# A change to a kernel

A Trainium2 kernel in Tile. Each change is traced through the code before it is run; then its result is given, and at the end why.

## The reference

~~~python
import jax, jax.numpy as jnp
from jax import lax
import numpy as np
D_MODEL = 2048
BATCH = 1
SEQ = 512
DEPTH = 1
GRID_W = 64
MIX_WIDTH = D_MODEL
CONV_WIDTH = MIX_WIDTH // 2
NA_HEADS = 16
NA_HEAD_DIM = (MIX_WIDTH - CONV_WIDTH) // NA_HEADS
NA_WIDTH = NA_HEADS * NA_HEAD_DIM
CONV_KERNEL = 31
WIN_ROWS_MAX = 8
WIN_COLS = 16
D_FF = 4 * D_MODEL
IN_COLS = 2 * CONV_WIDTH + 3 * NA_WIDTH
RMS_EPS = 1e-6
LN_EPS = 1e-5
NEG_INF = -1e30
kernel_name = "hybrid_conv_natten_encoder"
def rms_norm(x, g):
    xf = x.astype(jnp.float32)
    y = xf * lax.rsqrt(jnp.mean(xf * xf, axis=-1, keepdims=True) + RMS_EPS)
    return (y * g.astype(jnp.float32)).astype(x.dtype)
def layer_norm(x, g, b):
    xf = x.astype(jnp.float32)
    mu = jnp.mean(xf, axis=-1, keepdims=True)
    xc = xf - mu
    var = jnp.mean(xc * xc, axis=-1, keepdims=True)
    y = xc * lax.rsqrt(var + LN_EPS) * g.astype(jnp.float32) + b.astype(jnp.float32)
    return y.astype(x.dtype)
def conformer_conv_group(a, gate, w_dw, b_dw, ln_g, ln_b):
    u = a * jax.nn.sigmoid(gate)
    u = lax.conv_general_dilated(
        u, w_dw[:, None, :].astype(u.dtype),
        window_strides=(1,),
        padding=[(CONV_KERNEL // 2, CONV_KERNEL // 2)],
        dimension_numbers=("NWC", "WIO", "NWC"),
        feature_group_count=CONV_WIDTH,
    ) + b_dw.astype(u.dtype)
    return jax.nn.silu(layer_norm(u, ln_g, ln_b))
def neighbourhood_attention_group(q, k, v, rpb):
    B, T, _ = q.shape
    rows = T // GRID_W
    kr = min(WIN_ROWS_MAX, rows)
    r = np.arange(rows)
    c = np.arange(GRID_W)
    row_start = np.clip(r - kr // 2, 0, rows - kr)
    row_idx = row_start[:, None] + np.arange(kr)[None, :]
    col_start = np.clip(c - WIN_COLS // 2, 0, GRID_W - WIN_COLS)
    col_mask = (c[None, :] >= col_start[:, None]) & (c[None, :] < col_start[:, None] + WIN_COLS)
    dr = row_idx - r[:, None] + (WIN_ROWS_MAX - 1)
    dc = np.clip(c[None, :] - c[:, None], -(WIN_COLS - 1), WIN_COLS - 1) + (WIN_COLS - 1)
    bias = rpb[:, dr[:, None, :, None], dc[None, :, None, :]].astype(jnp.float32)
    def to_grid(t):
        return t.reshape(B, rows, GRID_W, NA_HEADS, NA_HEAD_DIM)
    qg, kg, vg = to_grid(q), to_grid(k), to_grid(v)
    k_rows = kg[:, row_idx]
    v_rows = vg[:, row_idx]
    s = jnp.einsum("brwhd,brkvhd->bhrwkv", qg, k_rows,
                   preferred_element_type=jnp.float32) * (NA_HEAD_DIM ** -0.5)
    s = jnp.where(col_mask[:, None, :], s + bias, NEG_INF)
    p = jax.nn.softmax(s.reshape(B, NA_HEADS, rows, GRID_W, kr * GRID_W), axis=-1)
    p = p.reshape(s.shape).astype(v.dtype)
    o = jnp.einsum("bhrwkv,brkvhd->brwhd", p, v_rows)
    return o.reshape(B, T, NA_WIDTH)
def setup_inputs(seed: int = 0) -> dict:
    key = jax.random.key(seed)
    ks = jax.random.split(key, 16)
    f32 = jnp.float32
    x = jax.random.normal(ks[0], (BATCH, SEQ, D_MODEL), f32)
    w_in = jax.random.normal(ks[1], (DEPTH, D_MODEL, IN_COLS), f32) * D_MODEL ** -0.5
    w_dw = jax.random.normal(ks[2], (DEPTH, CONV_KERNEL, CONV_WIDTH), f32) * CONV_KERNEL ** -0.5
    b_dw = jax.random.normal(ks[3], (DEPTH, CONV_WIDTH), f32) * 0.01
    conv_ln_g = 1.0 + 0.05 * jax.random.normal(ks[4], (DEPTH, CONV_WIDTH), f32)
    conv_ln_b = 0.01 * jax.random.normal(ks[5], (DEPTH, CONV_WIDTH), f32)
    rpb = 0.02 * jax.random.normal(ks[6], (DEPTH, NA_HEADS, 2 * WIN_ROWS_MAX - 1, 2 * WIN_COLS - 1), f32)
    w_out = jax.random.normal(ks[7], (DEPTH, MIX_WIDTH, D_MODEL), f32) * MIX_WIDTH ** -0.5
    w_up = jax.random.normal(ks[8], (DEPTH, D_MODEL, D_FF), f32) * D_MODEL ** -0.5
    w_down = jax.random.normal(ks[9], (DEPTH, D_FF, D_MODEL), f32) * D_FF ** -0.5
    pre_mix_g = 1.0 + 0.05 * jax.random.normal(ks[10], (DEPTH, D_MODEL), f32)
    post_mix_g = 1.0 + 0.05 * jax.random.normal(ks[11], (DEPTH, D_MODEL), f32)
    pre_mlp_g = 1.0 + 0.05 * jax.random.normal(ks[12], (DEPTH, D_MODEL), f32)
    post_mlp_g = 1.0 + 0.05 * jax.random.normal(ks[13], (DEPTH, D_MODEL), f32)
    return {"x": x, "w_in": w_in, "w_dw": w_dw, "b_dw": b_dw, "conv_ln_g": conv_ln_g,
            "conv_ln_b": conv_ln_b, "rpb": rpb, "w_out": w_out, "w_up": w_up, "w_down": w_down,
            "pre_mix_g": pre_mix_g, "post_mix_g": post_mix_g, "pre_mlp_g": pre_mlp_g,
            "post_mlp_g": post_mlp_g}
def reference(x, w_in, w_dw, b_dw, conv_ln_g, conv_ln_b, rpb, w_out, w_up, w_down,
              pre_mix_g, post_mix_g, pre_mlp_g, post_mlp_g):
    splits = [CONV_WIDTH, 2 * CONV_WIDTH, 2 * CONV_WIDTH + NA_WIDTH, 2 * CONV_WIDTH + 2 * NA_WIDTH]
    for l in range(DEPTH):
        h = rms_norm(x, pre_mix_g[l])
        proj = h @ w_in[l]
        a, gate, q, k, v = jnp.split(proj, splits, axis=-1)
        yc = conformer_conv_group(a, gate, w_dw[l], b_dw[l], conv_ln_g[l], conv_ln_b[l])
        ya = neighbourhood_attention_group(q, k, v, rpb[l])
        mix = jnp.concatenate([yc, ya], axis=-1) @ w_out[l]
        x = x + rms_norm(mix, post_mix_g[l])
        h = rms_norm(x, pre_mlp_g[l])
        f = jnp.square(jax.nn.relu(h @ w_up[l])) @ w_down[l]
        x = x + rms_norm(f, post_mlp_g[l])
    return x
_drawn_inputs = setup_inputs
def setup_inputs(seed=0):
    import zlib
    import numpy as np
    out = dict(_drawn_inputs(seed))
    spreads = {}
    factors = {'b_dw': 4.321, 'conv_ln_b': 7.182, 'rpb': 8.0}
    for name, (base, spread) in spreads.items():
        noise = np.random.default_rng([zlib.crc32(name.encode()), seed]).standard_normal(out[name].shape)
        drawn = base * np.exp(spread * noise) if base else spread * noise
        out[name] = __import__('jax').numpy.asarray(drawn.astype(out[name].dtype))
    for name, factor in factors.items():
        out[name] = (out[name] * factor).astype(out[name].dtype)
    return out
~~~

## The kernel

This version passes the check below. Parts that the changes do not touch are left out, as marked.

~~~python
from contextlib import ExitStack
import numpy as np
import concourse.bass as bass
import concourse.tile as tile
from concourse import mybir
from concourse._compat import with_exitstack
from concourse.masks import make_identity
F32 = mybir.dt.float32
F32R = mybir.dt.float32r
AF = mybir.ActivationFunctionType
ALU = mybir.AluOpType
AX = mybir.AxisListType
P = 128
T = 512
D = 2048
KT = D // P
F = 4 * D
CW = 1024
HEADS = 16
HD = 64
GW = 64
ROWS = T // GW
CK = 31
TAPPAD = CK // 2
WC = 16
RMS_EPS = 1e-6
LN_EPS = 1e-5
# ... lines 28 to 42 stand in the diff
    sb = ctx.enter_context(tc.tile_pool(name="sb", bufs=1))
    psp = ctx.enter_context(tc.tile_pool(name="ps", bufs=1, space=bass.MemoryType.PSUM))
    ctx.enter_context(tc.manual_schedule())
    Ah = sb.tile([P, KT, T], F32R, name="Ah")
    Al = sb.tile([P, KT, T], F32R, name="Al")
    M = sb.tile([P, 16, T], F32, name="M")
    S = sb.tile([P, 12, T], F32R, name="S")
    U = sb.tile([P, 2560], F32R, name="U")
    X = [sb.tile([P, D], F32, name=f"X{j}") for j in range(4)]
    G = sb.tile([P, D], F32, name="G")
    WR = [sb.tile([P, 1024], F32, name=f"WR{i}") for i in range(3)]
    WH = [sb.tile([P, 512], F32R, name=f"WH{i}") for i in range(4)]
    WL = [sb.tile([P, 512], F32R, name=f"WL{i}") for i in range(4)]
    PRM = sb.tile([P, PK], F32, name="PRM")
    ident = sb.tile([P, P], F32, name="ident")
    ones = sb.tile([P, 1], F32, name="ones")
    rb = sb.tile([P, T], F32, name="rb")
    junk = sb.tile([P, T], F32, name="junk")
    sm = sb.tile([P, 64], F32, name="sm")
    B = [psp.tile([P, 512], F32, name=f"B{i}") for i in range(8)]
    g1c = PRM[:, 0:16]
    g2c = PRM[:, 16:32]
    bdw = PRM[:, 32:40]
# ... lines 66 to 72 stand in the diff
    tmp = [X[0][:, 1344:1888], X[1][:, 1344:1888], X[3][:, 384:928], X[3][:, 928:1472]]
    up = [X[3][:, 1472:2016], G[:, 0:544], G[:, 544:1088], G[:, 1088:1632]]
    tl = [t[:, 0:T] for t in tmp]
    UH = [S[:, i, :] for i in range(8)]
    UL = [S[:, 8 + i, :] for i in range(4)] + [U[:, 512 * i:512 * i + 512] for i in range(4)]
    QH = [S[:, 0, :], S[:, 1, :]]
    QL = [S[:, 2, :], S[:, 3, :]]
    KH = [S[:, 4, :], S[:, 5, :]]
    KL = [S[:, 6, :], S[:, 7, :]]
    VH = [S[:, 8 + j // 2, 256 * (j % 2):256 * (j % 2) + 256] for j in range(4)]
    VL = [S[:, 10 + j // 2, 256 * (j % 2):256 * (j % 2) + 256] for j in range(4)]
    PTH = U[:, 0:1280]
    PTL = U[:, 1280:2560]
    f = lambda ap: ap.bitcast(F32)
    act = nc.scalar.activation
    V = nc.vector
    mm = nc.tensor.matmul
    clk = {"pe": 0.0, "dve": 0.0}
    def dv(c):
        clk["dve"] += c
# ... lines 93 to 132 stand in the diff
            if q["g"] is None:
                copy(h, raw)
                V.tensor_tensor(l, raw, f(h), ALU.subtract)
            else:
                copy(h, raw, q["g"])
                V.scalar_tensor_tensor(l, raw, q["g"], f(h), ALU.mult, ALU.subtract)
            dv(0.6 * q["w"] / 512)
            prepped[0] += 1
            if prepped[0] == len(pieces) or pieces[prepped[0]]["blk"] != q["blk"]:
                ensure_loaded(q["blk"] + 3)
    for kind, gi in SEQ:
# ... lines 144 to 158 stand in the diff
            k0 = 0
            if c == 0 and g == 0:
                steps.append(dict(kind="up0", c=c, g=g, k=3, p=fp, n=16, cost=10.4))
                k0 = 4
            for k in range(k0, 16):
                steps.append(dict(kind="up", c=c, g=g, k=k, p=fp + k, n=16, cost=2.6))
        for nb in range(4):
            last = c == NCH - 1 and nb == 3
            fp = add_pieces(8, 2, 512, res=([Ah[:, i, :] for i in range(8)], [Al[:, i, :] for i in range(8)]) if last else None)
            if last:
                for j in range(4):
                    steps.append(dict(kind="dseq", c=c, nb=nb, j=j, k=j, p=fp, n=4, cost=5.2))
            else:
                for k in range(8):
                    steps.append(dict(kind="down", c=c, nb=nb, k=k, p=fp + k, n=8, cost=2.6))
    nblk = blk
    assert tuple(wst.shape) == (nblk, P, 1024)
    vt = []
    t = 0.0
    for s in steps:
        vt.append(t)
        t += s["cost"] / 2.6
    vt.append(t)
    def at(v):
        i = 0
        while vt[i] < v - 1e-6:
            i += 1
        return i
    def first(kind, **kw):
        for i, s in enumerate(steps):
            if s["kind"] == kind and all(s[a] == b for a, b in kw.items()):
                return i
        raise KeyError(kind)
    bg_pe, bg = {}, {}
    def on_pe(v, fn):
        bg_pe.setdefault(at(v), []).append(fn)
    def on(v, fn):
        bg.setdefault(at(v), []).append(fn)
    def rstd(ss, n, scale, eps, col):
        v = sm[:, col + 4:col + 4 + n]
        s_ = sm[:, col + 8:col + 8 + n]
        r = sm[:, col:col + n]
        V.tensor_scalar(v, ss, scale, eps, ALU.mult, ALU.add)
        act(s_, v, AF.Sqrt)
        V.reciprocal(r, s_)
        V.tensor_tensor(s_, r, r, ALU.mult)
        V.tensor_tensor(s_, s_, v, ALU.mult)
        V.tensor_scalar(s_, s_, -0.5, 1.5, ALU.mult, ALU.add)
        V.tensor_tensor(r, r, s_, ALU.mult)
        dv(0.5)
        return r
    def bcast(r4, bank):
        for j in range(4):
            mm(B[bank][:, P * j:P * j + P], r4[:, j:j + 1].to_broadcast([P, P]), ident, start=True, stop=True)
    def colsum(src, bank):
        for j in range(4):
# ... lines 215 to 224 stand in the diff
        while a_done[0] <= min(k, KT - 1):
            i = a_done[0]
            copy(Ah[:, i, :], M[:, i, :], g1c[:, i:i + 1])
# ... lines 228 to 258 stand in the diff
    on(13, attn_setup)
    queue = []
    def grc(ap):
        return ap.rearrange("p (g r c) -> p g r c", g=8, r=8)
    def nat(ap):
        return ap.rearrange("p (r g c) -> p g r c", r=8, g=8)
    def evac_ag(gi):
        for i in range(4):
            V.tensor_tensor(tl[i], B[i], rb, ALU.mult)
            dv(0.6)
        for i in range(2):
            act(tl[2 + i], tl[2 + i], AF.Sigmoid)
        us = [up[2 * (gi % 2) + i] for i in range(2)]
        for i in range(2):
            nc.gpsimd.tensor_tensor(nat(us[i][:, TAPPAD:TAPPAD + T]), grc(tl[i]), grc(tl[2 + i]), ALU.mult)
        for d in range(CK):
            for i in range(2):
                j = 2 * gi + i
                src = us[i][:, d:d + T]
                if d == 0:
                    queue.append((0.35, lambda j=j, src=src: V.tensor_scalar(
                        M[:, j, :], src, wdw[:, j, 0:1], bdw[:, j:j + 1], ALU.mult, ALU.add)))
# ... lines 281 to 286 stand in the diff
        acc, sq = M[:, 14, :], M[:, 15, :]
        mub = up[0][:, 0:T]
# ... lines 289 to 298 stand in the diff
            else:
                t = rot[j % 3]
                act(t, M[:, j, :], AF.Square)
                nc.gpsimd.tensor_tensor(sq, sq, t, ALU.add)
        def center(j):
            V.tensor_tensor(M[:, j, :], M[:, j, :], mub, ALU.subtract)
            sqr(j)
        def fin(j):
# ... lines 307 to 327 stand in the diff
            dv(0.6)
        if gi < 3:
            split_qk()
    def split_qk():
        hs = QH + KH
        ls = QL + KL
        for i in range(4):
            copy(hs[i], tl[i])
            V.tensor_tensor(ls[i], tl[i], f(hs[i]), ALU.subtract)
# ... lines 337 to 350 stand in the diff
            V.scalar_tensor_tensor(VL[j], B[j][:, 0:256], r1[:, j:j + 1], f(VH[j]), ALU.mult, ALU.subtract)
            dv(0.4)
    def load_raw(h):
        nc.gpsimd.dma_start(RAW[h % 2], rawb[h])
    def make_comb(h):
        r = RAW[h % 2]
        win = bass.AP(tensor=r.tensor, offset=r.offset, ap=[list(r.ap[0]), [64, 3], [1, 256]])
        nc.gpsimd.tensor_tensor(comb.rearrange("p (a b) -> p a b", a=3), win,
                                mask.rearrange("p (a b) -> p a b", a=3), ALU.add)
    def windows(pp):
        return bass.AP(tensor=pp.tensor, offset=pp.offset + 64, ap=[list(pp.ap[0]), [320, 4], [1, 256]])
    def att_scores(h):
        hl = h % 4
        pr, o = hl // 2, 64 * (hl % 2)
        for half in range(2):
            bank = B[4 + half]
            for sl, b in enumerate(((1, 0), (3, 2))[half]):
                dst = bank[:, 256 * sl:256 * sl + 256]
                tq = slice(P * b, P * b + P)
                ks = slice(64 * START[b], 64 * START[b] + 256)
                qh, ql = QH[pr][o:o + 64, tq], QL[pr][o:o + 64, tq]
                kh, kl = KH[pr][o:o + 64, ks], KL[pr][o:o + 64, ks]
                mm(dst, qh, kh, start=True, stop=False, skip_group_check=True)
                mm(dst, qh, kl, start=False, stop=False, skip_group_check=True)
# ... lines 375 to 381 stand in the diff
                                   HD ** -0.5, comb[:, 256 * (1 - half):256 * (1 - half) + 512].rearrange("p (a b) -> p a b", a=2),
                                   ALU.mult, ALU.add)
# ... lines 384 to 401 stand in the diff
        clk["pe"] += 1.0
    def att_pt(h):
        for bank, o, n in ((6, 0, 512), (4, 512, 384), (5, 896, 384)):
            copy(PTH[:, o:o + n], B[bank][:, 0:n])
            V.tensor_tensor(PTL[:, o:o + n], B[bank][:, 0:n], f(PTH[:, o:o + n]), ALU.subtract)
        dv(1.6)
    def att_pv(h):
        pr = (h % 4) // 2
        vs = slice(P * pr, P * pr + P)
        lst = ((0, 0, 0, 256), (3, 256, 256, 256), (1, 512, 0, 384), (2, 896, 128, 384))
        first_ = True
        for kt, o, q0, n in lst:
            for a, b in ((VH, PTH), (VH, PTL), (VL, PTH)):
                mm(B[7][:, q0:q0 + n], a[kt][:, vs], b[:, o:o + n], start=first_,
                   stop=(kt == 2 and a is VL), skip_group_check=True)
                first_ = False
        clk["pe"] += 1.6
    def att_out(h):
        o = 64 * (h % 2)
        act(M[o:o + 64, 8 + h // 2, :], B[7][o:o + 64, :], AF.Copy)
# ... lines 422 to 433 stand in the diff
            on(max(v - 1, starts[h - 1] + 1 if h else 0), lambda h=h: make_comb(h))
            on_pe(v, lambda h=h: att_scores(h))
# ... lines 436 to 493 stand in the diff
    def oseq_post(j):
        act(junk, B[j], AF.Square, accum_out=ss[:, 4 * j + 3:4 * j + 4])
        V.tensor_tensor(M[:, 12 + j, :], B[j], G[:, 1536:2048], ALU.mult)
        if j in (1, 2):
            z_split(j - 1, (0, 1))
        r = tot_rstd(j, 20 if j % 2 else 32)
        add_scaled(j, r, (2, 3))
        for nb in (0, 1):
            xs = X[j][:, 512 * nb:512 * nb + 512]
            V.scalar_tensor_tensor(xs, M[:, 4 * nb + j, :], r, xs, ALU.mult, ALU.add)
        if j:
            z_split(j - 1, (2, 3) if j < 3 else range(4))
    def add_scaled(j, r, nbs):
        for nb in nbs:
            xs = X[j][:, 512 * nb:512 * nb + 512]
            copy(M[:, 4 * nb + j, :], M[:, 4 * nb + j, :], r)
            nc.gpsimd.tensor_tensor(xs, xs, M[:, 4 * nb + j, :], ALU.add)
    def z_transpose(j):
        for qd in range(4):
            for i in range(4):
                k = 4 * qd + i
                nc.tensor.transpose(B[4 + qd][:, P * i:P * i + P], X[j][:, P * k:P * k + P], ident)
        clk["pe"] += 1.6
    def z_split(j, qds):
        tk = slice(P * j, P * j + P)
        for qd in qds:
            src = B[4 + qd].rearrange("p (a b) -> p a b", a=4)
            hd = Ah[:, 4 * qd:4 * qd + 4, tk]
            copy(hd, src)
            V.tensor_tensor(Al[:, 4 * qd:4 * qd + 4, tk], src, f(hd), ALU.subtract)
    def x1_stat(j):
        act(M[:, j:16:4, :], X[j].rearrange("p (a b) -> p a b", a=4), AF.Square, accum_out=sm[:, j:j + 1])
    r2 = sm[:, 16:20]
    def r2_b():
        bcast(r2, 4)
        act(rb, B[4], AF.Copy)
    def evac_up(c, g):
        set_ = 4 * ((2 * c + g) % 2)
        for i in range(4):
            b = B[set_ + i]
            V.scalar_tensor_tensor(b, b, 0.0, rb, ALU.max, ALU.mult)
            act(b, b, AF.Square)
            copy(UH[4 * g + i], b)
            dv(0.6)
        for i in range(4):
            b = B[set_ + i]
            V.tensor_tensor(UL[4 * g + i], b, f(UH[4 * g + i]), ALU.subtract)
            dv(0.6)
    def evac_down(c, nb, set_):
        for j in range(4):
            m = M[:, 4 * nb + j, :]
            if c == 0:
                copy(m, B[set_ + j])
            else:
                V.tensor_tensor(m, B[set_ + j], m, ALU.add)
                dv(0.6)
            if c == NCH - 1:
                act(junk, m, AF.Square, accum_out=ss[:, 4 * j + nb:4 * j + nb + 1])
        if c == NCH - 1:
            for j in range(4):
                m = M[:, 4 * nb + j, :]
                nc.gpsimd.tensor_tensor(m, m, G[:, 512 * nb:512 * nb + 512], ALU.mult)
    def dseq_post(j, set_):
        m = M[:, 12 + j, :]
        V.tensor_tensor(m, B[set_ + j], m, ALU.add)
        act(junk, m, AF.Square, accum_out=ss[:, 4 * j + 3:4 * j + 4])
        mg = B[set_ + j] if j == 3 else m
        (V if j == 3 else nc.gpsimd).tensor_tensor(mg, m, G[:, 1536:2048], ALU.mult)
        r = tot_rstd(j, 20 if j % 2 else 32)
        off = 1 if j == 3 else 2
        add_scaled(j, r, range(off))
        for nb in range(off, 4):
            xs = X[j][:, 512 * nb:512 * nb + 512]
            V.scalar_tensor_tensor(xs, mg if nb == 3 else M[:, 4 * nb + j, :], r, xs, ALU.mult, ALU.add)
            if j == 3:
                nc.sync.dma_start(out[P * j:P * j + P, 512 * nb:512 * nb + 512], xs)
        if j == 3:
            nc.scalar.dma_start(out[P * j:P * j + P, 0:512], X[j][:, 0:512])
        else:
            nc.sync.dma_start(out[P * j:P * j + P], X[j])
    su = first("up0")
    bg.setdefault(su + 1, []).append(lambda: load_gains(gmlp))
    for j in range(4):
        bg.setdefault(su + 2 + j, []).append(lambda j=j: x1_stat(j))
    bg.setdefault(su + 7, []).append(lambda: rstd(sm[:, 0:4], 4, 1.0 / D, RMS_EPS, 16))
    bg_pe.setdefault(su + 9, []).append(r2_b)
    gap_until = 0.0
    set_ = 0
    for si, s in enumerate(steps):
        kind, p, k = s["kind"], s["p"], s["k"]
        lastk = k == s["n"] - 1
        if si == 0:
            for i in range(3):
                a_prep(i)
                ensure(i)
        elif kind == "ag" and s["gi"] == 0:
            a_prep(k + 2)
        if kind == "oseq" or kind == "dseq":
            ensure(p + 7 + (s["j"] + 1 if kind == "oseq" else 0))
# ... lines 593 to 602 stand in the diff
            fn()
        q = pieces[p]
        if k == 0 and kind == "down":
            set_ = 4 - set_
# ... lines 607 to 618 stand in the diff
                    z_transpose(3)
                    z_split(3, range(4))
                tk = slice(256 * half, 256 * half + 256)
                for kk in range(4):
                    qq = pieces[p + kk]
                    for n in range(4):
                        hh, ll = qq["h"][:, P * n:P * n + P], qq["l"][:, P * n:P * n + P]
                        mm(acc[n][:, tk], hh, Ah[:, kk, tk], start=(kk == 0 and half == 0), stop=False, skip_group_check=True)
                        mm(acc[n][:, tk], hh, Al[:, kk, tk], start=False, stop=False, skip_group_check=True)
                        mm(acc[n][:, tk], ll, Ah[:, kk, tk], start=False, stop=False, skip_group_check=True)
        elif kind == "v":
            for j in range(4):
                tk = slice(P * j, P * j + P)
                dst = acc[j][:, 0:256]
                mm(dst, Ah[:, k, tk], q["h"], start=(k == 0), stop=False)
                mm(dst, Al[:, k, tk], q["h"], start=False, stop=False)
# ... lines 635 to 653 stand in the diff
                set_ = 4 - set_
                acc = B[set_:set_ + 4]
            tk = slice(P * j, P * j + P)
            for kk in range(8):
                qq = pieces[p + kk]
                if kind == "oseq":
                    ah, al = Ah[:, 8 + kk, tk], Al[:, 8 + kk, tk]
                else:
                    ah, al = UH[kk][:, tk], UL[kk][:, tk]
                mm(acc[j], ah, qq["h"], start=(kk == 0 and kind == "dseq"), stop=False, skip_group_check=True)
                mm(acc[j], al, qq["h"], start=False, stop=False, skip_group_check=True)
                mm(acc[j], ah, qq["l"], start=False, stop=(kk == 7), skip_group_check=True)
# ... lines 666 to 670 left out
                dseq_post(j, set_)
        clk["pe"] += s["cost"]
        for fn in bg.get(si, ()):
            fn()
        while queue:
            it = queue[0]
            if it[0] == "gap":
                if gap_until == 0.0:
                    gap_until = si + it[1]
                if si < gap_until:
                    break
# ... lines 682 to 688 stand in the diff
            it[1]()
        if lastk:
            if kind == "ag":
                evac_ag(s["gi"])
            elif kind == "qk":
                evac_qk(s["gi"])
# ... lines 695 to 702 stand in the diff
                evac_down(s["c"], s["nb"], set_)
def _layout(inputs):
    f = {k: np.asarray(v) for k, v in inputs.items()}
    r, g, c = np.meshgrid(np.arange(8), np.arange(8), np.arange(8), indexing="ij")
    perm = (r * GW + g * 8 + c).transpose(1, 0, 2).reshape(-1)
    x = f["x"].reshape(T, D)
    xp = np.ascontiguousarray(x[perm])
    xT = np.ascontiguousarray(xp.T.reshape(8, 2, P, T).transpose(0, 2, 1, 3).reshape(8, P, 1024))
    def blocks(w, per):
        k, n = w.shape
        return w.reshape(k // (P * per), per, P, n).transpose(0, 2, 1, 3).reshape(-1, P, 1024)
    wi, wo, wu, wd = f["w_in"][0], f["w_out"][0], f["w_up"][0], f["w_down"][0]
    parts = []
    for kind, gi in SEQ:
        s = lambda o: wi[:, o + 256 * gi:o + 256 * gi + 256]
        if kind == "ag":
            parts.append(blocks(np.concatenate([s(0), s(1024)], 1), 2))
        elif kind == "qk":
# ... lines 721 to 728 stand in the diff
            parts.append(blocks(wu[:, o:o + 512], 2))
        for nb in range(4):
            parts.append(blocks(wd[FC * ch:FC * ch + FC, 512 * nb:512 * nb + 512], 2))
    wst = np.concatenate(parts, 0)
    cols = lambda v: v.reshape(-1, P).T
    pk = np.concatenate([cols(f["pre_mix_g"][0]), cols(f["pre_mlp_g"][0]), cols(f["b_dw"][0]),
                         cols(f["conv_ln_g"][0]), cols(f["conv_ln_b"][0]),
                         f["w_dw"][0].reshape(CK, 8, P).transpose(2, 1, 0).reshape(P, 8 * CK)], 1)
    rp = np.pad(f["rpb"][0], ((0, 0), (0, 0), (16, 16)))
    g2, rq, c8 = [a.reshape(-1) for a in np.meshgrid(np.arange(2), np.arange(8), np.arange(8), indexing="ij")]
    cq = g2 * 8 + c8
    jg, rk, ck = np.meshgrid(np.arange(6), np.arange(8), np.arange(8), indexing="ij")
    ri = rk.reshape(-1)[None, :] - rq[:, None] + 7
    ci = (jg * 8 + ck).reshape(-1)[None, :] - cq[:, None] + 15
    rawb = np.ascontiguousarray(rp[:, ri, ci])
    kg, _, kc = [a.reshape(-1) for a in np.meshgrid(np.arange(4), np.arange(8), np.arange(8), indexing="ij")]
    mask = np.zeros((P, 3, 256), np.float32)
    for v, b in ((0, 3), (1, 1), (2, 0)):
        cc = 16 * b + cq
        cs = np.clip(cc - WC // 2, 0, GW - WC)
        ckey = 8 * START[b] + kg * 8 + kc
        ok = (ckey[None, :] >= cs[:, None]) & (ckey[None, :] < cs[:, None] + WC)
        mask[:, v, :] = np.where(ok, 0.0, NEG)
    return perm, [("xT", xT), ("xp", xp), ("wst", wst), ("pk", np.ascontiguousarray(pk)),
                  ("gmix", f["post_mix_g"][0]), ("gmlp", f["post_mlp_g"][0]), ("rawb", rawb),
                  ("mask", mask.reshape(P, 768))]
def kernel(**inputs):
# ... lines 756 to 760 left out
    for name, a in arrs:
        a = np.ascontiguousarray(a)
        arrays[f"in_{name}_dram"] = a
        args.append(nc.dram_tensor(f"in_{name}_dram", a.shape, mybir.dt.from_np(a.dtype), kind="ExternalInput").ap())
    args.append(nc.dram_tensor("out_0_dram", (T, D), F32, kind="ExternalOutput").ap())
# ... lines 766 to 768 left out
    got = np.asarray(r.results[0]["out_0_dram"])
    y = np.empty_like(got)
    y[perm] = got
    return y.reshape(1, T, D)
~~~

## The check

Each version is built for the chip and then run in the instruction-level simulator with its race detector on. The run must end, and the outputs must be finite and agree with the reference within bounds. A version can fail by a data race, a semaphore race, a deadlock, NaN or inf, wrong values, a read of memory that it has not written, or a refusal by the build. The simulator fills memory that was never written with NaN and refuses most reads of bytes that still belong to an earlier tile. Tile gives a tile its slot at its first write; tiles of one tag take their slots in the order in which the code first writes them, while other ready work may be reordered; a deadlock over slots is found when the kernel is built. The race detector takes semaphore waits and drains, with what follows from them, as order. Queue order serves between TensorE's matmuls and transposes, except in the row-tile case below; on another engine it does not order a compute instruction's write after an earlier compute instruction's read, whatever the distance. It also counts as data races, when nothing orders them, two engines on one PSUM bank and 32-partition quadrant, reads included; two matmuls from different row tiles of one tiling mode into one bank and quadrant; and two Pool instructions in which different Q7 cores both read or both write the same 16 partitions, the cores being counted from each operand's start partition. A wait on an engine's compute instruction covers its earlier compute instructions. Most reads of SBUF or PSUM bytes last written under another tensor's name are refused, padding included.

## Change 1, to the kernel above

~~~diff
--- before.py
+++ after.py
@@ -28,15 +28,23 @@
 NEG = -1e30
 NCH = 8
 FC = F // NCH
-LEAD = 3
-TAP = 0.72
+TAP = 0.78
+TR = 5
+PV = 3
+OFF = 0.5
+PERIOD = (7.0, 6.0, 8.0, 8.0)
+LNC = 0.66
+SLACK = 0.6
+MARG = 2.5
 START = (0, 1, 3, 4)
 PBASE = (384, 0, 1024, 704)
 PW = 1344
 PK = 16 + 16 + 8 + 8 + 8 + 8 * CK
 SEQ = (("ag", 0), ("ag", 1), ("qk", 0), ("v", 0), ("ag", 2), ("qk", 1), ("v", 1), ("ag", 3),
        ("qk", 2), ("v", 2), ("qk", 3), ("v", 3))
-OUT = ((0, 0), (1, 0), (2, 0), (2, 1), (0, 1), (1, 1), (3, 0), (3, 1))
+YA, YC = tuple(range(8)), tuple(range(8, 16))
+OUT = ((0, YA[:6] + YC, "part"), (1, YA[:6] + YC, "part"), (2, YA[:6] + YC + YA[6:], "full"),
+       (0, YA[6:], "rest"), (1, YA[6:], "rest"), (3, YA, "open"), (3, YC, "seq"))
 @with_exitstack
 def encoder_layer(ctx, tc, xT, xp, wst, pk, gmix, gmlp, rawb, maskc, out):
     nc = tc.nc
@@ -66,7 +74,8 @@
     lng = PRM[:, 40:48]
     lnb = PRM[:, 48:56]
     wdw = PRM[:, 56:56 + 8 * CK].rearrange("p (j d) -> p j d", d=CK)
-    PP = [X[0][:, 0:PW], X[1][:, 0:PW]]
+    pp = X[0][:, 0:PW]
+    vraw = X[1][:, 0:1024]
     comb = X[2][:, 0:768]
     mask = X[2][:, 768:1536]
     RAW = [X[2][:, 1536:1920], X[3][:, 0:384]]
@@ -93,40 +102,46 @@
     def copy(o, i, scale=1.0):
         act(o, i, AF.Copy, scale=scale)
     pieces = []
+    ring = [0]
     blk = 0
     steps = []
     def add_pieces(n, per, width, gain=None, res=None):
         nonlocal blk
         first = len(pieces)
         for i in range(n):
-            pieces.append(dict(blk=blk + i // per, off=(i % per) * width, w=width,
+            a = b = ring[0]
+            if res is None:
+                if width == 512:
+                    a = (a + 1) // 2 * 2
+                ring[0] = b = a + width // 256
+            pieces.append(dict(blk=blk + i // per, off=(i % per) * width, w=width, a=a, b=b,
                                g=None if gain is None else g2c[:, i:i + 1],
                                res=None if res is None else (res[0][i], res[1][i])))
         blk += n // per
         return first
     loaded = [0]
     prepped = [0]
-    last_slot = [0]
     def load_block(b):
         t = WR[b % 3]
-        if b == 0:
-            nc.sync.dma_start(t[:, 0:512], wst[b][:, 0:512])
-            nc.sync.dma_start(t[:, 512:1024], wst[b][:, 512:1024])
-        else:
+        if b:
             nc.sync.dma_start(t, wst[b])
     def ensure_loaded(b):
         while loaded[0] <= min(b, nblk - 1):
             load_block(loaded[0])
             loaded[0] += 1
+    def ahead(p):
+        t = p
+        while t + 1 < len(pieces) and pieces[t + 1]["res"] is None and pieces[t + 1]["b"] - pieces[p]["a"] <= 8:
+            t += 1
+        return t
     def ensure(p):
         while prepped[0] <= min(p, len(pieces) - 1):
             q = pieces[prepped[0]]
             ensure_loaded(q["blk"])
             raw = WR[q["blk"] % 3][:, q["off"]:q["off"] + q["w"]]
             if q["res"] is None:
-                i = last_slot[0] % 4
-                last_slot[0] += 1
-                h, l = WH[i][:, :q["w"]], WL[i][:, :q["w"]]
+                i, o = q["a"] // 2 % 4, q["a"] % 2 * 256
+                h, l = WH[i][:, o:o + q["w"]], WL[i][:, o:o + q["w"]]
             else:
                 h, l = q["res"]
             q["h"], q["l"] = h, l
@@ -144,15 +159,14 @@
         fp = add_pieces(16, 4 if kind == "v" else 2, 256 if kind == "v" else 512)
         for k in range(16):
             steps.append(dict(kind=kind, gi=gi, k=k, p=fp + k, n=16, cost=1.3 if kind == "v" else 2.6))
-    for nb, half in OUT:
-        last = (nb, half) == (3, 1)
-        fp = add_pieces(8, 2, 512, res=(UH, UL) if last else None)
-        if last:
+    for gi, (nb, ks, mode) in enumerate(OUT):
+        fp = add_pieces(len(ks), 2, 512, res=(UH, UL) if mode == "seq" else None)
+        if mode == "seq":
             for j in range(4):
                 steps.append(dict(kind="oseq", j=j, p=fp, n=4, k=j, cost=5.2))
         else:
-            for k in range(8):
-                steps.append(dict(kind="out", nb=nb, half=half, k=k, p=fp + k, n=8, cost=2.6))
+            for i, kk in enumerate(ks):
+                steps.append(dict(kind="out", nb=nb, mode=mode, gi=gi, kk=kk, k=i, p=fp + i, n=len(ks), cost=2.6))
     for c in range(NCH):
         for g in range(2):
             fp = add_pieces(16, 2, 512, gain=True)
@@ -215,10 +229,7 @@
             mm(B[bank][:, j:j + 1], src[:, P * j:P * j + P], ones, start=True, stop=True)
     xt_loaded = [0]
     def load_xT(b):
-        if b == 0:
-            for i in range(2):
-                nc.scalar.dma_start(M[:, i, :], xT[0][:, 512 * i:512 * i + 512])
-        else:
+        if b:
             nc.scalar.dma_start(M[:, 2 * b:2 * b + 2, :], xT[b].rearrange("p (k t) -> p k t", k=2))
     a_done = [0]
     def a_prep(k):
@@ -228,31 +239,39 @@
             V.scalar_tensor_tensor(Al[:, i, :], M[:, i, :], g1c[:, i:i + 1], f(Ah[:, i, :]), ALU.mult, ALU.subtract)
             dv(0.66)
             a_done[0] += 1
-    nc.scalar.dma_start(PRM[:, 0:32], pk[:, 0:32])
-    load_xT(0)
-    ensure_loaded(0)
-    nc.gpsimd.memset(ones, 1.0)
+    nc.vector.memset(ones, 1.0)
+    nc.vector.memset(f(WH[3]), 0.0)
+    nc.gpsimd.dma_start(PRM[:, 0:32], pk[:, 0:32])
+    nc.sync.dma_start(M[:, 0, :], xT[0][:, 0:512])
+    nc.scalar.dma_start(WR[0][:, 0:512], wst[0][:, 0:512])
+    nc.sync.dma_start(M[:, 1, :], xT[0][:, 512:1024])
+    nc.sync.dma_start(WR[0][:, 512:1024], wst[0][:, 512:1024])
     copy(sm[:, 63:64], ones)
+    for i in range(7):
+        mm(B[7], WH[3][:, 0:P], WH[3], start=True, stop=True)
     load_xT(1)
     nc.scalar.dma_start(PRM[:, 32:], pk[:, 32:])
     for b in range(2, 8):
         on(b - 2, lambda b=b: load_xT(b))
-    for j in range(4):
-        on(4 + j, lambda j=j: nc.scalar.dma_start(X[j], xp[P * j:P * j + P]))
     make_identity(nc, ident)
-    def x_stat(j):
-        act(X[j], X[j], AF.Square, accum_out=sm[:, j:j + 1])
+    def x_stat(k):
+        a = tl[3]
+        if k == 0:
+            act(a, M[:, 0, :], AF.Square)
+        else:
+            act(tl[k % 3], M[:, k, :], AF.Square)
+            nc.gpsimd.tensor_tensor(a, a, tl[k % 3], ALU.add)
     r1 = sm[:, 16:20]
-    for j in range(4):
-        on(8 + 1.2 * j, lambda j=j: x_stat(j))
+    for k in range(16):
+        on(max(0, k - 3), lambda k=k: x_stat(k))
+    on_pe(14, lambda: colsum(tl[3], 7))
     def r1_b():
         bcast(r1, 4)
         act(rb, B[4], AF.Copy)
-    on(12.5, lambda: rstd(sm[:, 0:4], 4, 1.0 / D, RMS_EPS, 16))
-    on_pe(14, r1_b)
+    on(14, lambda: rstd(B[7][:, 0:4], 4, 1.0 / D, RMS_EPS, 16))
+    on_pe(15, r1_b)
     def attn_setup():
-        nc.gpsimd.memset(PP[0], 0.0)
-        nc.gpsimd.memset(PP[1], 0.0)
+        nc.gpsimd.memset(pp, 0.0)
         for u in up:
             nc.gpsimd.memset(u, 0.0)
         nc.gpsimd.dma_start(mask, maskc)
@@ -281,6 +300,12 @@
                 else:
                     queue.append((TAP, lambda j=j, src=src, d=d: V.scalar_tensor_tensor(
                         M[:, j, :], src, wdw[:, j, d:d + 1], M[:, j, :], ALU.mult, ALU.add)))
+        acc = M[:, 14, :]
+        for i in range(2):
+            j = 2 * gi + i
+            a = M[:, 0, :] if j == 1 else acc
+            if j:
+                queue.append((0.0, lambda a=a, j=j: nc.gpsimd.tensor_tensor(acc, a, M[:, j, :], ALU.add)))
         if gi == 3:
             layer_norm()
     def layer_norm():
@@ -289,10 +314,6 @@
         rot = [up[1][:, 0:T], up[2][:, 0:T], up[3][:, 0:T]]
         mean = sm[:, 32:36]
         q = queue.append
-        def sums():
-            nc.gpsimd.tensor_tensor(acc, M[:, 0, :], M[:, 1, :], ALU.add)
-            for j in range(2, 8):
-                nc.gpsimd.tensor_tensor(acc, acc, M[:, j, :], ALU.add)
         def sqr(j):
             if j == 0:
                 act(sq, M[:, 0, :], AF.Square)
@@ -307,21 +328,20 @@
             t = rot[j % 3]
             V.tensor_tensor(t, M[:, j, :], mub, ALU.mult)
             act(grc(M[:, j, :]), nat(t), AF.Silu, bias=lnb[:, j:j + 1], scale=lng[:, j:j + 1])
-        q((0.0, sums))
-        q(("gap", 5))
+        q(("gap", 2))
         q((0.1, lambda: (colsum(acc, 7), V.tensor_scalar(mean, B[7][:, 0:4], 1.0 / CW, None, ALU.mult))))
         q(("gap", 1))
         q((0.0, lambda: (bcast(mean, 7), copy(mub, B[7]))))
         q(("gap", 1))
         for j in range(8):
-            q((0.66, lambda j=j: center(j)))
+            q((LNC, lambda j=j: center(j)))
         q(("gap", 4))
         q((0.5, lambda: (colsum(sq, 7), rstd(B[7][:, 0:4], 4, 1.0 / CW, LN_EPS, 36))))
         q(("gap", 1))
         q((0.0, lambda: (bcast(sm[:, 36:40], 7), copy(mub, B[7]))))
         q(("gap", 1))
         for j in range(8):
-            q((0.66, lambda j=j: fin(j)))
+            q((LNC, lambda j=j: fin(j)))
     def evac_qk(gi):
         for i in range(4):
             V.tensor_tensor(tl[i], B[i], rb, ALU.mult)
@@ -337,14 +357,14 @@
             dv(0.66)
     def split_v():
         for j in range(4):
-            src = M[:, 14 + j // 2, 256 * (j % 2):256 * (j % 2) + 256]
+            src = vraw[:, 256 * j:256 * j + 256]
             copy(VH[j], src)
             V.tensor_tensor(VL[j], src, f(VH[j]), ALU.subtract)
             dv(0.35)
     def evac_v(gi):
         if gi == 3:
             for j in range(4):
-                copy(M[:, 14 + j // 2, 256 * (j % 2):256 * (j % 2) + 256], B[j][:, 0:256], r1[:, j:j + 1])
+                copy(vraw[:, 256 * j:256 * j + 256], B[j][:, 0:256], r1[:, j:j + 1])
             return
         for j in range(4):
             copy(VH[j], B[j][:, 0:256], r1[:, j:j + 1])
@@ -375,7 +395,6 @@
                 mm(dst, ql, kh, start=False, stop=True, skip_group_check=True)
         clk["pe"] += 1.3
     def att_soft1(h):
-        pp = PP[h % 2]
         w = windows(pp)
         for half in range(2):
             V.scalar_tensor_tensor(w[:, 2 * half:2 * half + 2, :], B[4 + half].rearrange("p (a b) -> p a b", a=2),
@@ -384,18 +403,17 @@
         V.tensor_reduce(sm[:, 48:52], w, AX.X, ALU.max, negate=True)
         dv(2.5)
     def att_exp(h):
-        w = windows(PP[h % 2])
+        w = windows(pp)
         for i in range(4):
             act(w[:, i, :], w[:, i, :], AF.Exp, bias=sm[:, 48 + i:49 + i], accum_out=sm[:, 52 + i:53 + i])
     def att_norm(h):
-        w = windows(PP[h % 2])
+        w = windows(pp)
         V.reciprocal(sm[:, 56:60], sm[:, 52:56])
         dv(0.1)
         for i in range(4):
             copy(w[:, i, :], w[:, i, :], sm[:, 56 + i:57 + i])
     TRB = (((0, 6), 0), ((0, 6), 0))
     def att_transpose(h):
-        pp = PP[h % 2]
         for bank, cols in ((6, (384, 0, 1088 + 128, 704 + 128)), (4, (512, 128, 960)), (5, (256, 1088, 704))):
             for i, c in enumerate(cols):
                 nc.tensor.transpose(B[bank][:, P * i:P * i + P], pp[:, c:c + P], ident)
@@ -422,12 +440,16 @@
     def plan_attention():
         starts = {}
         e = [vt[first("v", gi=g, k=15)] + 0.5 for g in range(4)]
-        period = (7.0, 8.0, 6.0, 6.0)
+        period = PERIOD
         for h in range(HEADS):
             g = h // 4
-            starts[h] = e[g] + 1.0 + period[g] * (h % 4)
+            starts[h] = e[g] + OFF + period[g] * (h % 4)
+            if h:
+                starts[h] = max(starts[h], starts[h - 1] + TR + 1)
         on(starts[11] + 0.5, split_qk)
-        on(starts[11] + 7.5, split_v)
+        on(starts[11] + TR + PV + 0.5, split_v)
+        late = vt[first("out", gi=0, k=0)]
+        assert starts[13] + TR + PV < late + 34 and starts[15] + TR + PV < late + 35
         for h in range(HEADS):
             v = starts[h]
             on(v - 4, lambda h=h: load_raw(h))
@@ -436,58 +458,57 @@
             on(v + 1, lambda h=h: att_soft1(h))
             on(v + 2, lambda h=h: att_exp(h))
             on(v + 3, lambda h=h: att_norm(h))
-            on_pe(v + 5, lambda h=h: att_transpose(h))
-            on(v + 5, lambda h=h: att_pt(h))
-            on_pe(v + 7, lambda h=h: att_pv(h))
-            on(v + 7, lambda h=h: att_out(h))
+            tr = TR
+            on_pe(v + tr, lambda h=h: att_transpose(h))
+            on(v + tr, lambda h=h: att_pt(h))
+            on_pe(v + tr + PV, lambda h=h: att_pv(h))
+            on(v + tr + PV, lambda h=h: att_out(h))
     plan_attention()
-    mix_done = [0]
-    def mix_prep(k):
-        while mix_done[0] <= k:
-            i = mix_done[0]
-            copy(Ah[:, i, :], M[:, i, :])
-            V.tensor_tensor(Al[:, i, :], M[:, i, :], f(Ah[:, i, :]), ALU.subtract)
-            dv(0.66)
-            mix_done[0] += 1
+    def mix_prep(kk):
+        src = M[:, (kk + 8) % 16, :]
+        copy(Ah[:, kk, :], src)
+        V.tensor_tensor(Al[:, kk, :], src, f(Ah[:, kk, :]), ALU.subtract)
+        dv(0.6)
     def flush():
         while queue:
             it = queue.pop(0)
             if it[0] != "gap":
                 dv(it[0])
                 it[1]()
-    s0 = first("out", nb=0, half=0, k=0)
+    s0 = first("out", gi=0, k=0)
+    for k in range(6):
+        bg.setdefault(s0 + k - 7, []).append(lambda k=k: mix_prep(k))
     for k in range(8):
-        bg.setdefault(s0 + k - 4 if k else s0 - 4, []).append(lambda k=k: (flush(), mix_prep(k)))
-    s1 = first("out", nb=2, half=1, k=0)
-    for k in range(8):
-        bg.setdefault(s1 + k - 3, []).append(lambda k=k: mix_prep(8 + k))
+        bg.setdefault(s0 + 3 + k, []).append(lambda k=k: (flush(), mix_prep(8 + k)))
+    for k in range(6, 8):
+        bg.setdefault(s0 + 28 + k, []).append(lambda k=k: mix_prep(k))
     def load_gains(src):
         nc.gpsimd.dma_start(G, bass.AP(tensor=src.tensor, offset=src.offset, ap=[[0, P], [1, D]]))
     def load_x():
         for j in range(4):
             nc.gpsimd.dma_start(X[j], xp[P * j:P * j + P])
-    bg.setdefault(s1 - 6, []).append(lambda: load_gains(gmix))
-    bg.setdefault(s1 + 8, []).append(load_x)
+    bg.setdefault(s0 + 14, []).append(lambda: load_gains(gmix))
+    bg.setdefault(s0 + 36, []).append(load_x)
     ss = sm[:, 0:16]
-    def evac_out(nb, half):
+    def evac_out(nb, mode, bank):
         gb = G[:, 512 * nb:512 * nb + 512]
         for j in range(4):
             m = M[:, 4 * nb + j, :]
-            if half == 0 and nb < 2:
-                copy(m, B[j])
-            elif nb < 2:
-                V.tensor_tensor(m, B[j], m, ALU.add)
-                act(junk, m, AF.Square, accum_out=ss[:, 4 * j + nb:4 * j + nb + 1])
-                dv(0.6)
-            elif half == 1:
-                act(junk, B[j], AF.Square, accum_out=ss[:, 4 * j + nb:4 * j + nb + 1])
-                V.tensor_tensor(m, B[j], gb, ALU.mult)
-                dv(0.6)
-        if half == 1 and nb < 2:
+            b = bank[j]
+            if mode == "part":
+                copy(m, b)
+                continue
+            if mode == "rest":
+                V.tensor_tensor(m, b, m, ALU.add)
+                b = m
+            act(junk, b, AF.Square, accum_out=ss[:, 4 * j + nb:4 * j + nb + 1])
+            if mode == "full":
+                V.tensor_tensor(m, b, gb, ALU.mult)
+            dv(0.6)
+        if mode == "rest":
             for j in range(4):
                 m = M[:, 4 * nb + j, :]
-                V.tensor_tensor(m, m, gb, ALU.mult)
-                dv(0.66)
+                nc.gpsimd.tensor_tensor(m, m, gb, ALU.mult)
     def tot_rstd(j, col):
         V.tensor_reduce(sm[:, 60 + j:61 + j], ss[:, 4 * j:4 * j + 4], AX.X, ALU.add)
         return rstd(sm[:, 60 + j:61 + j], 1, 1.0 / D, RMS_EPS, col)
@@ -593,10 +614,9 @@
         elif kind == "up0":
             ensure(p + 3)
         else:
-            extra = 0
-            if (kind == "out" and (s["nb"], s["half"]) == (3, 0)) or (kind == "down" and s["c"] == NCH - 1 and s["nb"] == 2):
-                extra = max(0, k - 4) * 2
-            ensure(p + LEAD + extra)
+            ensure(ahead(p))
+            if (kind == "out" and s["mode"] == "open") or (kind == "down" and s["c"] == NCH - 1 and s["nb"] == 2):
+                ensure(p + 3 + max(0, k - 4) * 2)
         start_pe = max(clk["pe"], 0)
         clk["dve"] = max(clk["dve"], start_pe - 0.6)
         for fn in bg_pe.get(si, ()):
@@ -607,12 +627,14 @@
         if kind == "up" or kind == "up0":
             set_ = 4 * ((2 * s["c"] + s["g"]) % 2)
         acc = B[set_:set_ + 4] if kind in ("up", "up0", "down", "dseq") else B[0:4]
+        if kind == "out" and (s["nb"], s["mode"]) == (1, "rest"):
+            acc = B[4:8]
         if kind in ("ag", "qk", "up"):
-            for n in range(4):
-                hh, ll = q["h"][:, P * n:P * n + P], q["l"][:, P * n:P * n + P]
-                mm(acc[n], hh, Ah[:, k, :], start=(k == 0), stop=False, skip_group_check=True)
-                mm(acc[n], hh, Al[:, k, :], start=False, stop=False, skip_group_check=True)
-                mm(acc[n], ll, Ah[:, k, :], start=False, stop=lastk, skip_group_check=True)
+            order = [(n, t) for t in range(3) for n in range(4)] if si == 0 else [(n, t) for n in range(4) for t in range(3)]
+            for n, t in order:
+                w = q["l" if t == 2 else "h"][:, P * n:P * n + P]
+                mm(acc[n], w, (Al if t == 1 else Ah)[:, k, :], start=(k == 0 and t == 0), stop=(lastk and t == 2),
+                   skip_group_check=True)
         elif kind == "up0":
             for half in range(2):
                 if half == 1:
@@ -635,19 +657,15 @@
                 mm(dst, Ah[:, k, tk], q["l"], start=False, stop=lastk)
         elif kind in ("out", "down"):
             if kind == "out":
-                kk = k + 8 * s["half"]
-                keep = s["nb"] >= 2
-                ah, al = Ah[:, kk, :], Al[:, kk, :]
-                st = k == 0 and not (keep and s["half"] == 1)
-                en = lastk and not (keep and s["half"] == 0)
+                ah, al = Ah[:, s["kk"], :], Al[:, s["kk"], :]
             else:
                 ah, al = UH[k], UL[k]
-                st, en = k == 0, lastk
+            st, en = k == 0, lastk and s.get("mode") != "open"
             for j in range(4):
                 tk = slice(P * j, P * j + P)
                 mm(acc[j], ah[:, tk], q["h"], start=st, stop=False, skip_group_check=True)
-                mm(acc[j], al[:, tk], q["h"], start=False, stop=False, skip_group_check=True)
-                mm(acc[j], ah[:, tk], q["l"], start=False, stop=en, skip_group_check=True)
+                mm(acc[j], ah[:, tk], q["l"], start=False, stop=False, skip_group_check=True)
+                mm(acc[j], al[:, tk], q["h"], start=False, stop=en, skip_group_check=True)
         elif kind in ("oseq", "dseq"):
             j = s["j"]
             if kind == "dseq" and j == 0:
@@ -682,7 +700,7 @@
                 gap_until = 0.0
                 queue.pop(0)
                 continue
-            if clk["dve"] + it[0] > clk["pe"] - (1.9 if lastk else 0.0):
+            if clk["dve"] + it[0] > clk["pe"] - (MARG if lastk else SLACK):
                 break
             queue.pop(0)
             dv(it[0])
@@ -695,8 +713,8 @@
             elif kind == "v":
                 evac_v(s["gi"])
             elif kind == "out":
-                if not (s["nb"] >= 2 and s["half"] == 0):
-                    evac_out(s["nb"], s["half"])
+                if s["mode"] != "open":
+                    evac_out(s["nb"], s["mode"], acc)
             elif kind == "up":
                 evac_up(s["c"], s["g"])
             elif kind == "down":
@@ -721,8 +739,9 @@
             parts.append(blocks(np.concatenate([s(2048), s(3072)], 1), 2))
         else:
             parts.append(blocks(s(4096), 4))
-    for nb, half in OUT:
-        parts.append(blocks(wo[1024 * half:1024 * half + 1024, 512 * nb:512 * nb + 512], 2))
+    for nb, ks, _ in OUT:
+        rows = np.concatenate([np.arange(P) + P * ((k + 8) % 16) for k in ks])
+        parts.append(blocks(wo[rows, 512 * nb:512 * nb + 512], 2))
     for ch in range(NCH):
         for g_ in range(2):
             o = FC * ch + 512 * g_
~~~

### Trace

1. Hunks in order.
- Constants: LEAD dropped, TR=5, PV=3, OFF=0.5, PERIOD=(7,6,8,8); OUT becomes seven groups.
- PP[0..1] become one pp in X[0]; vraw in X[1][:, 0:1024].
- WH/WL ring in 256-column units; ahead(p); block 0 no longer loaded in load_block or load_xT.
- Prologue: memsets of ones and f(WH[3]), block-0 DMAs, seven warm-up matmuls into B[7]; x_stat from M via tl; colsum and rstd on B[7]; r1_b at 15.
- Layer-norm sum spread into evac_ag, acc = M[:,14].
- Attention plan, mix_prep, load_gains, load_x retimed; evac_out by mode; (1,"rest") on B[4:8]; matmul order; host rows of wo.

2. Times. ag and qk groups span 16, v groups 8. The v groups end with k=15 at 55.5, 95.5, 135.5, 159.5; late = 160. Base starts: 56.5, 96.5, 136.5, 160.5. Heads 0-3: 56.5 to 77.5. Heads 4-7: 96.5 to 114.5. Heads 8-11: 136.5, 144.5, 152.5, 160.5. Head 12: max(160.5, 166.5) = 166.5; 13: max(168.5, 172.5) = 172.5; 14: 178.5; 15: max(184.5, 184.5) = 184.5. Asserts: 180.5 < 194 and 192.5 < 195 hold.

3. Ring. Eight units map to slot a//2%4, offset a%2*256. ahead allows b − a(p) ≤ 8, so the piece in use is not overwritten; v groups hold 16 units, so alignment stays even. The "open" extra: p = fp+k, target fp+k+3+2(k−4). For k=4 fp+7, k=5 fp+10, k=7 fp+16, which is past the eight res pieces (fp+8..15) and is the first up piece. Its a equals a(fp+7)+2, the next slot after fp+7, freed with fp+4. ahead stops at res pieces, and k=0..4 reach fp+k+3 as before. Up0 needs four pieces, four slots. oseq's ensure reaches p+7+j+1, four ring pieces at most. The ring holds.

4. Block 0. `ensure_loaded(0)` later counts block 0 as loaded without a DMA, and the prologue fills both halves of WR[0], M[:,0] and M[:,1]. All have a writer.

5. Warm-up. `nc.vector.memset(f(WH[3]), 0.0)` writes a float32r tile through a float32 view, and `mm(B[7], WH[3][:, 0:P], WH[3], ...)` reads it as float32r. Every other float32r matmul operand in the printed code is written by an instruction whose output is float32r (`copy(h, raw)`, `V.tensor_tensor(l, ...)`); f() appears only on reads. This is the first float32-typed producer of a float32r operand. The Trainium skill, "DMA: Bandwidth & Descriptors", treats a float32r destination as a cast; on whether the build demands a rounding producer for a matmul, the Trainium skill does not say. The bytes are written under WH3's own name, and zeros give finite results. The question of a build refusal stays open.

6. x_stat against xT loads. x_stat(k) is issued at max(0,k−3); block b (rows 2b, 2b+1) at b−2. At step 0: load_xT(2), then k=0..3, rows 0..3, loaded in the prologue. k=4 at 1 (block 2 at 0), k=14 at 11 (block 7 at 5), k=15 at 12. a=tl[3]=X[3][:, 928:1472], scratch tl[0..2]; attn_setup at 13 clears `up`, disjoint columns. colsum at PE step 14, rstd reads B[7][:, 0:4] once as the sole PSUM input of tensor_scalar, r1_b at PE step 15, evac_ag at the end of step 15 reads rb. xT is permuted by the same perm as xp, so token order matches. The conv queue first writes M[:,0] after step 15.

7. Single pp. Starts differ by at least TR+1 = 6: transpose of h at v+5, soft1 of h+1 at v+7 or later. Gap columns stay zero from the memset. Banks 4, 5: att_pt(h) at v+5, scores(h+1) on PE at v+6. PTH: pv(h) at v+8, next pt at v+11. In the half-step zones `at` keeps these orders.

8. Q, K, V overwrite with PV=3. Group 0's last pv is 85.5 (at 85.5 in the v zone 88-96? no: qk1 spans 72-88, so step 86); evac_v(1) comes at 95.5. Last scores 77.5, split_qk(1) at step 87. Group 1: last pv 122.5, evac_v(2) 135.5; scores 114.5, evac_qk(2) at 127. Group 2: scores(11) PE step 161; split_qk at 161 in bg, after it. pv(11) at 168.5 → PE step 169; split_v at 169 in bg, after it. pv(12) at 175. tl holds q,k of group 3 from step 151 to 161 and nothing else writes tl. vraw (X[1][:, 0:1024]) lies clear of tmp[1] at 1344.

9. acc in M[:,14]. att_out writes M[:, 8+h//2]; heads 12, 13 write M[:,14] at step 175 and 181; heads 14, 15 write M[:,15] (sq) at 187, 193. a_prep and x_stat finish reading M[:,14] before step 15. The adds: j=1 gives M0+M1, j=2..7 add in queue order after their taps. flush first runs at s0+3 = 163, so the layer norm ends by 163, ahead of 175. Flush's colsum and bcast use B[7]: att_out(10) at step 161 and pv(11) at 169 bracket it. For earlier draining, the queue runs after bg, and pv and att_out share one step, so B[7] is free.

10. mix_prep. Ah[:,0..5] from M[:,8..13] at s0−7+k. Those are step indices, and the steps before s0 belong to v3, k=9..15, cost half: s0−7 is time 156.5, step k=9 of v3. Two consequences follow.
- mix_prep(k) runs after step v3 k=9+k and overwrites Ah[:,k], Al[:,k]; v3 has already consumed index k ≤ 5, and no later in-projection remains. That part is safe.
- Sources: M[:,12] needs heads 8, 9: att_out at 144.5 → step 145, and 152.5. M[:,13] needs heads 10 and 11: att_out(10) at 160.5 → step 161, att_out(11) at 168.5 → step 169.

11. mix_prep(5) is at s0−2, time 159, before both. So `src = M[:, (kk + 8) % 16, :]` for kk=5 reads M[:,13] while it still holds row block 13 of xT from `load_xT(6)`. It is the same tile M, written and finite, so no read refusal and no NaN. `mix_prep` runs once for kk=5 (ranges 0..5, 8..15, 6..7), so nothing redoes it. mix_prep(4) at 158.5 follows att_out(9) at 152.5 and is right. Out groups 0, 1, 2 and "open" all multiply Ah[:,5] by wo rows 1664..1791: 128 of 2048 mix channels carry raw x of unit variance in place of attention output. The asserts cover only heads 13 and 15.

12. Recheck of starts[11]: e[2] = 135.5+0.5 = 136, plus OFF 0.5, plus period[2]=8 times 3 = 160.5. SEQ sums to 16+16+16+8+16+16+8+16+16+8 = 136 for the end of v2, matching. The finding stands.

13. Rest. evac of group 0 at s0+13 writes M[:,0..3], after mix_prep(8..15) ends at s0+10. Group 1's evac at s0+27 writes M[:,4..7]. mix_prep(6,7) at s0+34, 35 follow att_out(15) at s0+33 and precede their use at s0+42. Group 2 writes M[:,8..11] at s0+43. G is loaded at s0+14, after the layer norm's use of `up`. load_x at s0+36 follows transpose(15) at s0+30. Host rows (k+8)%16 match mix_prep.

14. Weighing. Tile orders the accesses traced, so no race is seen. A build refusal on the warm-up operand would come first but rests on behaviour not shown. The stale read of M[:,13] is certain on every schedule, finite, and reaches every output column. The forecast is wrong values.

Verdict before the run: it gives wrong values (chance of passing: 5 in 100).

### Result

The version gave wrong values.

~~~text
output 0 (1, 512, 2048): relative error 3.863e-01 (under 2e-2 is asked for); farthest at (0, 291, 1391): 0.2777096629142761 for 3.584472179412842
~~~

## Trying a fix

Steps 10 and 11 found it: `mix_prep(5)` at `s0 - 2` precedes heads 10 and 11. The message's 3.863e-01 against 2e-2, with 0.2777 for 3.5845 at (0, 291, 1391), is that finite corruption. The repair delays both preparation and first use of `kk=5`.

~~~diff
--- before.py
+++ after.py
@@ -44,5 +44,5 @@
        ("qk", 2), ("v", 2), ("qk", 3), ("v", 3))
 YA, YC = tuple(range(8)), tuple(range(8, 16))
-OUT = ((0, YA[:6] + YC, "part"), (1, YA[:6] + YC, "part"), (2, YA[:6] + YC + YA[6:], "full"),
+OUT = ((0, YA[:5] + YC + YA[5:6], "part"), (1, YA[:6] + YC, "part"), (2, YA[:6] + YC + YA[6:], "full"),
        (0, YA[6:], "rest"), (1, YA[6:], "rest"), (3, YA, "open"), (3, YC, "seq"))
 @with_exitstack
@@ -477,6 +477,7 @@
                 it[1]()
     s0 = first("out", gi=0, k=0)
-    for k in range(6):
+    for k in range(5):
         bg.setdefault(s0 + k - 7, []).append(lambda k=k: mix_prep(k))
+    bg.setdefault(s0 + 11, []).append(lambda: mix_prep(5))
     for k in range(8):
         bg.setdefault(s0 + 3 + k, []).append(lambda k=k: (flush(), mix_prep(8 + k)))
~~~

`att_out(11)` runs at `s0 + 9`, `mix_prep(5)` now at `s0 + 11`, and group 0 uses `kk=5` at `s0 + 13`. The host takes its rows from the same `OUT`, so weights follow. `kk=8+k` moves to `s0 + 5 + k`, still after its preparation at `s0 + 3 + k`. Piece counts, ring slots and memory stay unchanged. A second value fault hidden by the first is the remaining risk; the other sources checked are complete when read. Chance of passing: 90 in 100.

The patched version passed the check.

The run confirms that build, race detector and comparison accept the patched order; the patched version was not run on a chip. The patch cures the fault: it moves one preparation and puts `kk=5` last in group 0, which gives up only that early split and leaves the rest of the change. The two edits were run together. The assert on `starts[13]` and `starts[15]` still leaves `starts[11]` unguarded, a place to mend.

## Why change 1 failed

The deciding rule comes from the code: a read traced before its producer gets the row's earlier contents. Under one tensor's name those are written bytes, so nothing refuses the read. Before the change, `bg.setdefault(s1 + k - 3, [])` split this row at `s1 + 2`, which is `s0 + 26`, long after head 11. The early callbacks at `s0 + k - 7` took that distance away.

The trace in hindsight. One slip is found, without effect on the result: step 6 gives `tl[3]` as `X[3][:, 928:1472]`, which is `tmp[3]`; `tl = [t[:, 0:T] for t in tmp]` makes it columns 928:1440. Steps 10 and 11 decided the case, and the recount agrees with them.

The doubt left open in step 5 is settled for the build: the float32 memset of `f(WH[3])` feeding the warm-up matmuls was accepted, and the patched version keeps it. Its behaviour on a chip was not run. The runs reported no race. The trace named no second fault, and the run of the patched version showed none.

To carry over. When a change retimes callbacks in a hand-planned schedule, convert step indices and virtual times to one scale and check each moved read or write: the last write that a read needs must stand before that read. A reused buffer that still holds older finite data under the same name raises no refusal, only wrong values.
